# A change to a kernel

A Trainium2 kernel in Tile. Each change is traced through the code before it is run; then its result is given, and at the end why.

## The inputs

From the reference program:

~~~python
D_MODEL = 1024
BATCH = 1
SEQ = 1024
DEPTH = 1
DEC_BATCH = 8
DEC_SEQ = 1
PAST_LEN = 8192
PAGE_SIZE = 128
LRU_WIDTH = D_MODEL
LRU_BLOCKS = 16
LRU_BLOCK = LRU_WIDTH // LRU_BLOCKS
CONV_W = 4
LRU_C = 8.0
N_HEADS = 16
N_KV = 4
HEAD_DIM = D_MODEL // N_HEADS
GROUP = N_HEADS // N_KV
WINDOW = 128
Q_W = N_HEADS * HEAD_DIM
KV_W = N_KV * HEAD_DIM
N_MEM = 256
N_XHEADS = 4
XHEAD_DIM = D_MODEL // N_XHEADS
XW = N_XHEADS * XHEAD_DIM
N_BRANCH = 3
D_FF = -(-8 * D_MODEL // (3 * 256)) * 256
LN_EPS = 1e-5
ALPHA = (2 * DEPTH) ** 0.25
BETA = (8 * DEPTH) ** -0.25
COL_WIDTHS = (LRU_WIDTH, LRU_WIDTH, Q_W, KV_W, KV_W, XW, N_BRANCH * D_MODEL)
SPLIT_IDX = [int(c) for c in np.cumsum(COL_WIDTHS)[:-1]]
IN_COLS = int(sum(COL_WIDTHS))
kernel_name = "hybrid_rglru_swa_memxattn_decode_step"
_drawn_inputs = setup_inputs
def setup_inputs(seed: int = 0) -> dict:
    key = jax.random.key(seed)
    ks = iter(jax.random.split(key, 40))
    nrm = lambda shape, s=1.0: jax.random.normal(next(ks), shape, jnp.float32) * s
    L = DEPTH
    a_init = jax.random.uniform(next(ks), (L, LRU_WIDTH), jnp.float32, 0.9, 0.999)
    return {
        "x_prompt": nrm((BATCH, SEQ, D_MODEL)),
        "x_sample": nrm((DEC_BATCH, DEC_SEQ, D_MODEL)),
        "state_conv": nrm((L, DEC_BATCH, CONV_W - 1, LRU_WIDTH)),
        "state_h": nrm((L, DEC_BATCH, LRU_WIDTH)),
        "cache_win_k": nrm((L, DEC_BATCH, WINDOW, N_KV, HEAD_DIM)),
        "cache_win_v": nrm((L, DEC_BATCH, WINDOW, N_KV, HEAD_DIM)),
        "cache_mem_k": nrm((L, DEC_BATCH, N_MEM, N_XHEADS, XHEAD_DIM)),
        "cache_mem_v": nrm((L, DEC_BATCH, N_MEM, N_XHEADS, XHEAD_DIM)),
        "mem_prompt": nrm((BATCH, N_MEM, D_MODEL)),
        "w_mem_kv": nrm((L, D_MODEL, 2 * XW), D_MODEL ** -0.5),
        "w_in": nrm((L, D_MODEL, IN_COLS), D_MODEL ** -0.5),
        "b_gates": nrm((L, N_BRANCH, D_MODEL), 0.02),
        "conv_w": nrm((L, CONV_W, LRU_WIDTH), CONV_W ** -0.5),
        "conv_b": nrm((L, LRU_WIDTH), 0.02),
        "lru_wa": nrm((L, LRU_BLOCKS, LRU_BLOCK, LRU_BLOCK), LRU_BLOCK ** -0.5),
        "lru_ba": nrm((L, LRU_WIDTH), 0.02),
        "lru_wx": nrm((L, LRU_BLOCKS, LRU_BLOCK, LRU_BLOCK), LRU_BLOCK ** -0.5),
        "lru_bx": nrm((L, LRU_WIDTH), 0.02),
        "lru_lambda": jnp.log(a_init) - jnp.log1p(-a_init),
        "sinks": nrm((L, N_HEADS), 0.5),
        "w_branch": nrm((L, N_BRANCH, D_MODEL, D_MODEL), D_MODEL ** -0.5),
        "w_out": nrm((L, D_MODEL, D_MODEL), BETA * D_MODEL ** -0.5),
        "ln1_g": 1.0 + nrm((L, D_MODEL), 0.02),
        "ln1_b": nrm((L, D_MODEL), 0.02),
        "w_gate_up": nrm((L, D_MODEL, 2 * D_FF), D_MODEL ** -0.5),
        "w_down": nrm((L, D_FF, D_MODEL), BETA * D_FF ** -0.5),
        "ln2_g": 1.0 + nrm((L, D_MODEL), 0.02),
        "ln2_b": nrm((L, D_MODEL), 0.02),
    }
def setup_inputs(seed=0):
    import zlib
    import numpy as np
    out = dict(_drawn_inputs(seed))
    spreads = {}
    factors = {'b_gates': 37.608,
     'lru_ba': 8.0,
     'lru_bx': 7.369,
     'sinks': 30.685,
     'ln1_g': 2.716,
     'ln1_b': 2.797,
     'ln2_g': 7.88,
     'ln2_b': 8.752}
    for name, (base, spread) in spreads.items():
        noise = np.random.default_rng([zlib.crc32(name.encode()), seed]).standard_normal(out[name].shape)
        drawn = base * np.exp(spread * noise) if base else spread * noise
        out[name] = __import__('jax').numpy.asarray(drawn.astype(out[name].dtype))
    for name, factor in factors.items():
        out[name] = (out[name] * factor).astype(out[name].dtype)
    return out
~~~

## The kernel

This version passes the check below. Parts that the changes do not touch are left out, as marked.

~~~python
import math
from collections import deque
from contextlib import ExitStack
from functools import partial
from itertools import chain
import concourse.bass as bass
import concourse.tile as tile
from concourse import mybir
F32 = mybir.dt.float32
F32R = mybir.dt.float32r
AF = mybir.ActivationFunctionType
ALU = mybir.AluOpType
AX = mybir.AxisListType
PSUM = bass.MemoryType.PSUM
DRAM = bass.MemoryType.DRAM
P = 128
D = 1024
KT = D // P
TP = 1024
NB = 8
T = TP + NB
CH = ((0, 384), (384, 384), (768, 264))
# ... lines 23 to 32 stand in the diff
QS = 272
UNITS = (
    ("xq", 0), ("lru", 0), ("gate", 0), ("xq", 1), ("lru", 1), ("gate", 1), ("xq", 2), ("lru", 2), ("gate", 2),
    ("xq", 3), ("lru", 3), ("gate", 3), ("k", 0), ("lru", 4), ("v", 0), ("q", 0), ("lru", 5), ("gate", 4),
# ... lines 37 to 42 stand in the diff
NEG = -1.0e30
GELU_C = math.sqrt(2.0 / math.pi)
GELU_A = math.sqrt(0.044715)
V_BG, V_CW, V_CB, V_BA, V_BX, V_LAM = 0, 24, 56, 64, 72, 80
V_G1, V_B1, V_G2, V_B2, V_SNK, V_SNKD, V_EPS, V_N = 88, 96, 104, 112, 120, 136, 137, 138
class Builder:
    def __init__(self, ctx, tc, io):
        self.nc = tc.nc
        self.tc = tc
        self.io = io
        self.ctx = ctx
    def slot(self, kind, c, name, which, n=None):
        tag = f"{kind}{c}"
        return self.slots[which].tile([P, n or CH[c][1]], F32R, tag=tag, name=name, bufs=8)
    def bank(self, tag, name):
        return self.psum.tile([P, 512], F32, tag=tag, name=name, bufs=BANKS[tag])
    def split(self, hi, lo, src):
        ins = self.nc.scalar.copy(hi, src).ins
        self.nc.vector.tensor_sub(lo, src, hi.bitcast(F32))
        return ins
    def split_scaled(self, hi, lo, src, scale):
        nc = self.nc
        nc.scalar.mul(hi, src, scale)
        nc.vector.scalar_tensor_tensor(lo, src, scale, hi.bitcast(F32), op0=ALU.mult, op1=ALU.subtract)
    def half_raw(self, src, n, name):
        r = self.wpool.tile([P, D // 2], F32, tag="raw", name=name, bufs=6)
        self.last_load = self.nc.sync.dma_start(r[:, :n], src).ins
        return r
# ... lines 71 to 73 left out
    def weights(self, src, n, name):
        out = []
        for e, o in enumerate(range(0, n, D // 2)):
            nh = min(D // 2, n - o)
            raw = self.half_raw(src[:, o:o + nh], nh, f"{name}r{e}_")
            hi, lo = self.half_pair(f"{name}{e}_")
            self.last_split = self.split(hi[:, :nh], lo[:, :nh], raw[:, :nh])
            out += [(hi[:, i:i + P], lo[:, i:i + P]) for i in range(0, nh, P)]
        return out
    def mm3(self, ps, terms, closes=True):
        nc = self.nc
        last = len(terms) - 1
        for i, ((sh, sl), (mh, ml)) in enumerate(terms):
            nc.tensor.matmul(ps, sh, mh, start=i == 0, stop=False)
            nc.tensor.matmul(ps, sh, ml, start=False, stop=False)
            self.last_mm = nc.tensor.matmul(ps, sl, mh, start=False, stop=closes and i == last).ins
    def mm_tile(self, w, act, c, name, tag="mm", nk=KT):
        n = CH[c][1]
        ps = self.bank(tag, name)
        self.mm3(ps[:, :n], [(w[k], act[k][c]) for k in range(nk)])
        return ps[:, :n]
    def load_branch(self, br, c):
        act = self.act.setdefault(br, [[None] * 3 for _ in range(KT)])
        t0, n = CH[c]
        for k in range(KT):
            hi, lo = (self.slot(e, c, f"b{br}{e}{k}_{c}", br == "s") for e in "HL")
            self.nc.sync.dma_start(lo.bitcast(F32), self.scr[br][:, k, t0:t0 + n])
            self.split(hi, lo, lo.bitcast(F32))
            act[k][c] = (hi, lo)
    def setup(self):
        nc, ctx, tc, io = self.nc, self.ctx, self.tc, self.io
        self.cst = ctx.enter_context(tc.tile_pool(name="cst", bufs=1))
        self.psum = ctx.enter_context(tc.tile_pool(name="psum", bufs=1, space=PSUM))
        self.dram = ctx.enter_context(tc.tile_pool(name="scr", bufs=1, space=DRAM))
        self.ident = self.cst.tile([P, P], F32, name="ident")
        self.ones = self.cst.tile([P, P], F32R, name="ones")
# ... lines 110 to 116 stand in the diff
        nc.sync.dma_start(self.ident, io["cst"][:, 0:P])
    def zt(self, name):
        return self.z.tile([P, T], F32, tag="z", name=name, bufs=9)
    def x_quarter(self, kh, th, p):
        t = self.zt(f"x{kh}{th}{p}")
        self.x_loaded = self.nc.sync.dma_start(t, self.io["xQ"][kh, 2 * th + p]).ins
        return t
    def combos(self, load, quarter):
        nc = self.nc
        ts = [[None] * 7, [None] * 7]
        for i in reversed(range(7)):
            for p in range(2):
                ts[p][i] = tuple(self.tp.tile([P, 4, QS], F32R, tag="t", name=f"t{e}{i}_{p}", bufs=28) for e in "hl")
        raw, t = [{}, {}], [{}, {}]
        def keep(i, p, src, sign=1.0):
            hi, lo = (a[:, :, :QN] for a in ts[p][i])
            src = src.rearrange("p (k n) -> p k n", k=4)
            if sign < 0:
                self.split_scaled(hi, lo, src, sign)
            else:
                self.split(hi, lo, src)
        def fetch(*where):
            for p in range(2):
                for kh, th in where:
                    raw[p][kh, th] = self.x_quarter(kh, th, p)
# ... lines 142 to 171 left out
    def fast_load(self, u, src0, src1):
        h = D // 2
        st = {"raw": [[None, None], [None, None]], "u": u}
        def load(*halves):
            for j, e in halves:
                src = (src0, src1)[j]
                st["raw"][j][e] = self.half_raw(src[:, e * h:(e + 1) * h], h, f"ur{u}_{j}{e}")
        st["load"] = load
        return st
    def fast_quarter(self, st, i):
        nc, ((a11, a12), (a21, a22)), u = self.nc, st["raw"], st["u"]
        if i in (1, 2, 4, 5):
            src = self.w1.tile([P, D // 2], F32, tag="sum", name=f"us{u}_{i}", bufs=3)
            a, b = {1: (a21, a22), 2: (st.get(1), a11), 4: (a11, a21), 5: (st.get(2), a12)}[i]
            nc.vector.tensor_add(src, a, b)
            st[i] = src
        else:
            src = {0: a11, 3: a12, 6: a22}[i]
        hi, lo = self.half_pair(f"u{u}_{i}")
        self.split(hi, lo, src)
        st["q", i] = hi, lo
    def fast_product(self, st, i, p, ts, ps, opens):
        nc = self.nc
        sh, sl = st["q", i]
        th, tl = ts[p][i]
        mm = partial(nc.tensor.matmul, ps, skip_group_check=not opens)
        for k in range(4):
            w, xh, xl = slice(k * P, (k + 1) * P), th[:, k, :QN], tl[:, k, :QN]
# ... lines 200 to 202 left out
    def fast_step(self, st, i, ts, finish):
        nc, u = self.nc, st["u"]
        cols = lambda th, p: slice(HT * th + QN * p, HT * th + QN * (p + 1))
        small = lambda tag, p: self.w1.tile([P, QN], F32, tag=tag, name=f"{tag}{u}_{p}", bufs=2)
# ... lines 207 to 224 left out
                nc.vector.tensor_add(st["za"][:, cols(0, p)], c, st["s", 0, p])
            elif i == 4:
                nc.vector.scalar_tensor_tensor(st["zb"][:, cols(1, p)], b, -1.0, st["s", 1, p], op0=ALU.mult,
                                               op1=ALU.subtract)
            elif i == 5:
                nc.vector.tensor_add(st["za"][:, cols(1, p)], d, st["s", 2, p])
# ... lines 231 to 240 left out
        nc, io, tc = self.nc, self.io, self.tc
# ... lines 242 to 246 left out
        self.side, self.pumped = (deque(), deque()), 0
        n = len(UNITS)
        finish = [Finish(self, kind, j) for kind, j in UNITS]
        st = {}
        def load(u):
            a, b = finish[u].rows
            st[u] = self.fast_load(u, io["win"][a], io["win"][b])
            if u:
                st[u]["load"]((0, 0), (0, 1), (1, 0), (1, 1))
# ... lines 256 to 262 left out
        todo = [(u, i) for u in range(n) for i in range(7)]
        ahead = 3
# ... lines 265 to 280 left out
        hi = self.zt(f"hi_{name}{m}")
        zp, hp = z[:, :TP], hi[:, :TP]
        nc.scalar.mul(hp.bitcast(F32R), zp, scale)
        nc.vector.scalar_tensor_tensor(zp.bitcast(F32R), zp, scale, hp, op0=ALU.mult, op1=ALU.subtract)
# ... lines 285 to 287 left out
        nc, io = self.nc, self.io
# ... lines 289 to 308 left out
        nc, io = self.nc, self.io
# ... lines 310 to 317 left out
        nc, io = self.nc, self.io
# ... lines 319 to 341 left out
        for tt, ps in enumerate(pv):
# ... lines 343 to 407 left out
        last = None
# ... lines 409 to 422 left out
    def win_load(self, kv):
        nc, ph = self.nc, self.ph
        rows = lambda i: slice((i % 2) * 64, (i % 2) * 64 + 64)
# ... lines 426 to 431 left out
            st = ph.tile([P, TP], F32R, tag="st", name=f"st{kv}_{g}", bufs=6)
# ... lines 433 to 438 left out
    def win_scores(self, kv, ops, b):
        nc = self.nc
        nk = 2 if b else 1
        n = nk * P
        k0 = max(b - 1, 0) * P
        msk = self.mask[:, 256 - n:]
        ks, q, _ = ops
        snk = self.nsnk[:, 4 * kv:4 * kv + 4]
        st = self.sm.tile([P, 12], F32, tag="bst", name=f"bst{kv}_{b}", bufs=4)
        p = self.ph.tile([P, 4, 257], F32, tag="p", name=f"bp{kv}_{b}", bufs=3)
        pg = [p[:, g, :n] for g in range(4)]
# ... lines 450 to 472 left out
    def win_values(self, kv, ops, b, pg):
        nc = self.nc
        nk, vs = len(range(max(b - 1, 0), b + 1)), ops[2]
# ... lines 476 to 486 left out
        for i in range(2):
            ob = self.ph.tile([64, 256], F32, tag="ob", name=f"bob{kv}_{b}_{i}", bufs=4)
            o = ov[:, i * 256:(i + 1) * 256]
            nc.scalar.copy(ob, o[64:128, :])
            nc.vector.tensor_add(ob, o[0:64, :], ob)
            dst = self.scr["s"][:, 2 * kv + i, b * P:(b + 1) * P].rearrange("(e d) t -> d e t", e=2)
            nc.sync.dma_start(dst, ob.rearrange("p (e t) -> p e t", e=2))
    def windows(self, fill):
        self.mask = self.ph.tile([P, 256], F32, tag="mask", name="mask", bufs=1)
        self.nc.sync.dma_start(self.mask, self.io["cst"][:, P:P + 256])
        nxt, last = self.win_load(0), None
        fill(2)
        for kv in range(4):
            ops = nxt
            for b in range(8):
                pg = self.win_scores(kv, ops, b)
                if last:
                    fill(1)
                    self.win_values(*last)
                last = kv, ops, b, pg
                if b == 4 and kv < 3:
                    nxt = self.win_load(kv + 1)
        fill(1)
        self.win_values(*last)
    def product(self, step, br, m, c, wb, gate):
        nc = self.nc
# ... lines 513 to 528 stand in the diff
        ops = {}
        for m, c in order:
            if m == 0 and (c or br != "s"):
                self.load_branch(br, c)
            if c == 0:
                gate = self.gp.tile([P, T], F32, tag="gate", name=f"gt{br}{m}", bufs=2)
                nc.sync.dma_start(gate, self.scr["g"][:, 8 * n_ + m, :])
                ops[m] = self.weights(self.io["wbr"][8 * n_ + m], D, f"wb{br}{m}"), gate
            self.product(step, br, m, c, *ops[m])
            yield
    def lru_consts(self):
        nc = self.nc
        lam = self.vec[:, V_LAM:V_LAM + KT]
# ... lines 542 to 544 left out
        e, z, z2, acc, t = (w[:, 24 + 8 * i:32 + 8 * i] for i in range(5))
        self.nsnk = self.cst.tile([P, 16], F32, name="nsnk")
        nc.vector.tensor_scalar_mul(self.nsnk, self.vec[:, V_SNK:V_SNK + 16], -1.0)
        self.hbg = self.cst.tile([P, 24], F32, name="hbg")
        nc.vector.tensor_scalar_mul(self.hbg, self.vec[:, V_BG:V_BG + 24], 0.5)
        nc.vector.tensor_scalar_mul(self.hba, self.vec[:, V_BA:V_BA + 8], 0.5)
        nc.vector.tensor_scalar_mul(self.hbx, self.vec[:, V_BX:V_BX + 8], 0.5)
        nc.vector.scalar_tensor_tensor(t, lam, -1.0, lam, op0=ALU.mult, op1=ALU.max)
        nc.scalar.activation(e, t, AF.Exp, scale=-1.0)
# ... lines 554 to 563 left out
        nc.vector.scalar_tensor_tensor(t, acc, 2.0, t, op0=ALU.mult, op1=ALU.add)
# ... lines 565 to 567 left out
    def lru_setup(self):
        self.scv = self.cst.tile([P, KT, 3, NB], F32, name="scv")
        self.scvo = self.cst.tile([P, KT, 3, NB], F32, name="scvo")
        self.sh = self.cst.tile([P, KT, NB], F32, name="sh")
# ... lines 572 to 578 left out
        nc, io = self.nc, self.io
# ... lines 580 to 583 left out
    def lru(self, m, xr, yr):
        nc, io, vec = self.nc, self.io, self.vec
# ... lines 586 to 591 left out
        nc.scalar.activation(xc, xr, AF.Identity, bias=col(V_CB), scale=cw[3])
# ... lines 593 to 601 left out
        wgh, wgl = (self.z.tile([P, 256], F32R, tag=f"wg{e}", name=f"wg{e}{m}", bufs=1) for e in "hl")
        self.split(wgh, wgl, wr)
        a, ti = self.zt(f"tr{m}"), self.zt(f"ti{m}")
        for c, (t0, n) in enumerate(THIRDS):
            xch, xcl = (self.z.tile([P, n], F32R, tag=f"xc{e}", name=f"xc{e}{m}_{c}", bufs=1) for e in "hl")
# ... lines 607 to 615 left out
        th = self.zt(f"th{m}")
        nc.scalar.activation(th, a, AF.Tanh, bias=sp2, scale=sp2)
        yield
        nc.scalar.activation(a, a, AF.Exp, bias=sp4n, scale=sp4n)
        yield
        sq = self.zt(f"sq{m}")
        nc.scalar.activation(sq, th, AF.Sqrt)
        stt(th, a, 1.0, th, op0=ALU.add, op1=ALU.mult)
        yield
        stt(sq, a, 1.0, sq, op0=ALU.add, op1=ALU.mult)
        nc.gpsimd.tensor_scalar(a, th, -1.0, 1.0, op0=ALU.mult, op1=ALU.add)
        yield
        stt(ti, ti, 0.5, sq, op0=ALU.mult, op1=ALU.mult)
# ... lines 629 to 636 left out
        nc.scalar.activation(g, yr, AF.Square, scale=GELU_A)
        yield
        stt(g, g, 1.0, yr, op0=ALU.add, op1=ALU.mult)
        nc.scalar.activation(g, g, AF.Tanh, scale=GELU_C)
# ... lines 641 to 643 left out
        stt(g, sq, 0.5, g, op0=ALU.mult, op1=ALU.mult)
# ... lines 645 to 647 left out
        rows = self.sm.tile([NB, 256], F32, tag="drow", name=f"drow_{name}{m0}", bufs=1)
        ps = self.bank("o", f"drt_{name}{m0}")
# ... lines 650 to 654 left out
        nc, io, ph = self.nc, self.io, self.dp
# ... lines 656 to 671 left out
        ps = self.bank("o", f"dct{h}")
# ... lines 673 to 675 left out
        st = self.sm.tile([P, 8], F32, tag="cst", name=f"dcst{h}", bufs=4)
# ... lines 677 to 708 left out
        nc, io, dp = self.nc, self.io, self.dp
        krow = dp.tile([NB, 256], F32, tag="krow", name="krow", bufs=1)
        ps = self.bank("mm", "dkt")
# ... lines 712 to 732 left out
    def dec_win_softmax(self):
        nc, dp = self.nc, self.dp
        ps = self.bank("mm", "dst")
        nc.tensor.transpose(ps[:, :P], self.dec_sc, self.ident)
        pr = dp.tile([P, P], F32, tag="dsp", name="dsp", bufs=1)
        st = self.sm.tile([P, 8], F32, tag="cst", name="dsst", bufs=4)
        snk = self.vec[:, V_SNKD:V_SNKD + 1]
# ... lines 740 to 742 left out
        nc.scalar.activation(pr, ps[:, :P], AF.Exp, bias=st[:, 0:1], scale=1.0, accum_out=st[:, 1:2])
        nc.scalar.activation(st[:, 2:3], snk, AF.Exp, bias=st[:, 0:1], scale=1.0)
# ... lines 745 to 747 left out
        ps = self.bank("mm", "dpt")
        nc.tensor.transpose(ps[:, :P], pr, self.ident)
        nc.scalar.copy(self.dec_sc, ps[:, :P])
    def dec_win_values(self):
        nc, io, dp = self.nc, self.io, self.dp
        out = self.bank("mm", "dso")[:, :P]
        for b in range(NB):
            vv = dp.tile([P, 256], F32, tag="dk", name=f"dsv{b}", bufs=2)
            nc.sync.dma_start(vv, io["cwv"][b])
            nc.sync.dma_start(vv[0:1, :], self.vd[b:b + 1, :])
            for j in range(2):
                o = slice(b * 16 + 8 * j, b * 16 + 8 * j + 8)
                nc.tensor.matmul(out[:, o], vv[:, j * P:(j + 1) * P], self.dec_sc[:, o], start=True, stop=True)
# ... lines 761 to 812 stand in the diff
        for m in range(KT):
            nc.vector.scalar_tensor_tensor(r[m], r[m], self.vec[:, gcol + m:gcol + m + 1], rs, op0=ALU.mult,
                                           op1=ALU.mult)
            emit(m, r[m])
    def norm_step(self):
        if self.norm is not None:
            with self.tc.issue_after(self.last_mm):
                next(self.norm, None)
# ... lines 821 to 835 stand in the diff
            if m == 1:
                nc.vector.tensor_add(s1, r[0], r[1])
            elif m:
                nc.vector.tensor_add(s1, s1, r[m])
            if m:
                nc.gpsimd.tensor_add(s2, s2, sq)
        for m in range(KT):
            ps = product(m, last=m < LATE)
            if m in NORM_AT:
                self.norm_step()
# ... lines 846 to 854 stand in the diff
                with self.tc.issue_after(self.last_mm):
                    c0 = self.bank("o", "c0")[:, :n]
# ... lines 857 to 863 stand in the diff
        nc.tensor.matmul(e1, ones, s1, start=True, stop=False)
# ... lines 865 to 871 stand in the diff
        nc.scalar.activation(rs, rs, AF.Sqrt, bias=self.vec[:, V_EPS:V_EPS + 1])
        for m in range(KT):
            (nc.vector if m < 3 else nc.gpsimd).tensor_sub(r[m], r[m], mu)
        nc.vector.reciprocal(rs, rs)
        self.norm_step()
# ... lines 877 to 980 stand in the diff
        self.wpool = self.ctx.enter_context(pool("wpool"))
# ... lines 982 to 993 stand in the diff
                        next(jobs, None)
                with pool("ph1") as self.ph, pool("dp2") as self.dp:
# ... lines 996 to 1010 stand in the diff
        base, step = {"xq": (28, 1), "q": (16, 1), "k": (24, 1), "v": (26, 1), "gate": (36, 1), "lru": (0, 8)}[kind]
        first = base + (j if kind == "lru" else 2 * j)
        self.rows = first, first + step
    def late(self, dst, ps):
        nc, b = self.b.nc, self.b
        if self.kind == "gate":
            m = 2 * self.j + 1
            nc.scalar.activation(dst, ps, AF.Tanh, bias=b.hbg[:, m:m + 1], scale=-0.5)
        else:
            nc.scalar.mul(dst, ps, -1.0)
    def done(self, za, zb):
        nc, b, io, j = self.b.nc, self.b, self.b.io, self.j
        if self.kind == "gate":
            for z, m in ((za, 2 * j), (zb[:, HT:], 2 * j + 1)):
                nc.scalar.activation(z, z, AF.Tanh, bias=b.hbg[:, m:m + 1], scale=0.5)
            for e, z in enumerate((za, zb)):
                nc.sync.dma_start(b.scr["g"][:, 2 * j + e, :], z)
        elif self.kind == "lru":
            b.side[0].append(b.lru(j, za, zb))
        elif self.kind == "v":
            b.side[0].append(b.v_rows((za, zb)))
        else:
            scale = {"xq": 1.0 / 16.0, "q": 0.125, "k": 1.0}[self.kind]
            sign = -1.0 if self.kind == "q" else 1.0
# ... lines 1035 to 1054 left out
def _pack(i):
# ... lines 1056 to 1062 left out
    def cols(v):
# ... lines 1064 to 1074 left out
    o["wbr"] = np.concatenate([mtiles(f["w_branch"][0, n]) for n in range(3)], axis=0)
    o["wout"] = mtiles(f["w_out"][0])
    o["wgu"] = mtiles(f["w_gate_up"][0])
    o["wdn"] = mtiles(f["w_down"][0])
# ... lines 1079 to 1113 left out
    return tuple(np.ascontiguousarray(a) for a in outs)
def _program():
    import concourse.bacc as bacc
    nc = bacc.Bacc("TRN2", target_bir_lowering=False, num_devices=1, dynamic_dma_scratch_size=1024)
    io = {n: nc.dram_tensor(n, s, F32, kind="ExternalInput").ap() for n, s in _INS.items()}
    io.update({n: nc.dram_tensor(n, s, F32, kind="ExternalOutput").ap() for n, s in _OUTS.items()})
# ... lines 1120 to 1128 left out
~~~

## The check

Each version is built for the chip and then run in the instruction-level simulator with its race detector on. The run must end, and the outputs must be finite and agree with the reference within bounds. A version can fail by a data race, a semaphore race, a deadlock, NaN or inf, wrong values, a read of memory that it has not written, or a refusal by the build. The simulator fills memory that was never written with NaN and refuses most reads of bytes that still belong to an earlier tile. Tile gives a tile its slot at its first write; tiles of one tag take their slots in the order in which the code first writes them, while other ready work may be reordered; a deadlock over slots is found when the kernel is built. The race detector takes semaphore waits and drains, with what follows from them, as order. Queue order serves between TensorE's matmuls and transposes, except in the row-tile case below; on another engine it does not order a compute instruction's write after an earlier compute instruction's read, whatever the distance. It also counts as data races, when nothing orders them, two engines on one PSUM bank and 32-partition quadrant, reads included; two matmuls from different row tiles of one tiling mode into one bank and quadrant; and two Pool instructions in which different Q7 cores both read or both write the same 16 partitions, the cores being counted from each operand's start partition. A wait on an engine's compute instruction covers its earlier compute instructions. Most reads of SBUF or PSUM bytes last written under another tensor's name are refused, padding included.

## Change 1, to the kernel above

~~~diff
--- before.py
+++ after.py
@@ -23,10 +23,9 @@
 NM = 256
 NF = 22
 DEC_AT = (1, 2, 4)
-FPARTS = ((0, 8), (8, 7), (15, 7))
+FIRST = 6
 NORM_AT = (0, 3)
 LATE = 4
-LAST_CH = ((0, 0, 384), (1, 0, 384), (2, 0, 264))
 BANKS = {"mm": 3, "s": 2, "t": 2, "o": 1}
 HT = T // 2
 QN = T // 4
@@ -37,6 +36,8 @@
     ("q", 1), ("lru", 6), ("gate", 5), ("q", 2), ("lru", 7), ("gate", 6), ("q", 3), ("gate", 7), ("gate", 8),
     ("gate", 9), ("gate", 10), ("gate", 11),
 )
+GROUPS = 2
+ENTRIES = ((0, (0,)), (1, (0,)), (0, (1,)), (1, (1,))) + tuple((f, (0, 1)) for f in range(2, NF))
 THIRDS = ((0, 344), (344, 344), (688, 344))
 ALPHA = 2.0 ** 0.25
 LN_EPS = 1e-5
@@ -110,7 +111,7 @@
         self.vec = self.cst.tile([P, V_N], F32, name="vec")
         nc.vector.memset(self.ones.bitcast(F32), 1.0 / D)
         self.shift = self.cst.tile([P, P], F32R, name="shift")
-        nc.vector.memset(self.shift.bitcast(F32), -2.0 / 256)
+        nc.vector.memset(self.shift.bitcast(F32), -1.0 / 256)
     def load_consts(self):
         nc, io = self.nc, self.io
         nc.sync.dma_start(self.vec, io["vec"])
@@ -513,16 +514,17 @@
         t0, n = CH[c]
         ps = self.mm_tile(wb, self.act[br], c, f"br{br}{m}_{c}")
         t = gate[:, t0:t0 + n]
-        dst = self.M[m][:, t0:t0 + n]
-        if step == 0:
-            nc.vector.scalar_tensor_tensor(dst, t, 1.0, ps, op0=ALU.add, op1=ALU.mult)
-            return
-        nc.vector.scalar_tensor_tensor(t, t, 1.0, ps, op0=ALU.add, op1=ALU.mult)
-        nc.vector.tensor_add(dst, dst, t)
-        if step == 2:
-            hi, lo = (self.slot(e, c, f"m{e}{m}_{c}", 0) for e in "HL")
-            self.split(hi, lo, dst)
-            self.merged[m][c] = (hi, lo)
+        if step:
+            nc.vector.scalar_tensor_tensor(t, t, 1.0, ps, op0=ALU.add, op1=ALU.mult)
+        for g in range(GROUPS):
+            a, b = max(t0, g * HT), min(t0 + n, (g + 1) * HT)
+            if a >= b:
+                continue
+            dst = self.H[g][:, m, a - g * HT:b - g * HT]
+            if step:
+                nc.vector.tensor_add(dst, dst, gate[:, a:b])
+            else:
+                nc.vector.scalar_tensor_tensor(dst, gate[:, a:b], 1.0, ps[:, a - t0:b - t0], op0=ALU.add, op1=ALU.mult)
     def branch(self, step, br):
         nc, n_ = self.nc, "asc".index(br)
         order = [(m, c) for c in range(3) for m in range(2)] + [(m, c) for m in range(2, KT) for c in range(3)]
@@ -761,52 +763,106 @@
         res = dp.tile([P, KT, NB], F32, tag="dout", name="dout", bufs=1)
         self.dec_heads(res, out.rearrange("p (b j e g) -> p b j e g", b=NB, j=2, e=2), False)
         nc.sync.dma_start(self.scr["s"][:, :, TP:T], res)
-    def resident(self, src, nk, name, which):
-        nc = self.nc
-        raws = [self.half_raw(src[:, o:min(o + 512, nk * P)], min(512, nk * P - o), f"{name}r{o}")
-                for o in range(0, nk * P, 512)]
+    def wide(self, name):
+        return self.arena.tile([P, HT], F32R, tag="u", name=name, bufs=56)
+    def temp(self, name):
+        return self.late.tile([P, HT], F32, tag="w", name=name, bufs=9)
+    def load_rows(self, src, name):
+        hi, lo = self.wide(f"{name}h"), self.wide(f"{name}l")
+        self.nc.sync.dma_start(lo.bitcast(F32), src)
+        self.split(hi, lo, lo.bitcast(F32))
+        return hi, lo
+    def streamed(self, src, nk, acts, pss):
+        nc = self.nc
+        for k0 in range(0, nk, 4):
+            n = min(4, nk - k0)
+            w = self.weights(src[:, k0 * P:(k0 + n) * P], n * P, f"sw{self.seq()}_")
+            for c, ps in enumerate(pss):
+                for j, (sh, sl) in enumerate(w):
+                    k = k0 + j
+                    mh, ml = acts[k][c]
+                    nc.tensor.matmul(ps, sh, mh, start=k == 0, stop=False)
+                    nc.tensor.matmul(ps, sh, ml, start=False, stop=False)
+                    self.last_mm = nc.tensor.matmul(ps, sl, mh, start=False, stop=self.closes and k == nk - 1).ins
+    def seq(self):
+        self.count += 1
+        return self.count
+    def pieces(self, pair):
+        return [tuple(a[:, c * QN:(c + 1) * QN] for a in pair) for c in range(2)]
+    def branch_group(self, g):
+        nc, io = self.nc, self.io
+        cols = slice(g * HT, (g + 1) * HT)
+        acts = [self.pieces(self.load_rows(self.scr["s"][:, k, cols], f"bs{g}_{k}")) for k in range(KT)]
+        merged = []
+        for m in range(KT):
+            gate = self.temp(f"gts{g}_{m}")
+            nc.sync.dma_start(gate, self.scr["g"][:, 8 + m, cols])
+            pss = [self.bank("mm", f"brs{g}_{m}_{c}")[:, :QN] for c in range(2)]
+            self.streamed(io["wbr"][8 + m], KT, acts, pss)
+            if m in NORM_AT:
+                self.norm_step()
+            for c, ps in enumerate(pss):
+                t = gate[:, c * QN:(c + 1) * QN]
+                nc.vector.scalar_tensor_tensor(t, t, 1.0, ps, op0=ALU.add, op1=ALU.mult)
+            dst = self.H[g][:, m, :]
+            (nc.gpsimd if m < 6 else nc.vector).tensor_add(dst, dst, gate)
+            hi, lo = self.wide(f"mh{g}_{m}"), self.wide(f"ml{g}_{m}")
+            self.split(hi, lo, dst)
+            merged.append(self.pieces((hi, lo)))
+        return merged
+    def out_group(self, g, merged, between):
+        nc, io = self.nc, self.io
+        cols = slice(g * HT, (g + 1) * HT)
+        rs = [self.H[g][:, m, :] for m in range(KT)]
+        s1 = self.temp(f"o1s{g}")
+        for m in range(KT):
+            xr = self.temp(f"xres{g}_{m}")
+            nc.sync.dma_start(xr, io["xT"][:, m, cols])
+            nc.scalar.mul(xr, xr, ALPHA)
+            pss = [self.bank("mm", f"op{g}_{m}_{c}")[:, :QN] for c in range(2)]
+            self.streamed(io["wout"][m], KT, merged, pss)
+            for c, ps in enumerate(pss):
+                o = slice(c * QN, (c + 1) * QN)
+                nc.vector.scalar_tensor_tensor(rs[m][:, o], ps, 0.5, xr[:, o], op0=ALU.mult, op1=ALU.add)
+            self.add_up(s1, rs, m, nc.gpsimd if m < 6 else nc.vector)
+            between(m)
+        def emit(m, v):
+            nc.scalar.activation(v, v, AF.Identity, bias=self.vec[:, V_B1 + m:V_B1 + m + 1])
+        self.norm_start(self.layer_norm(rs, s1, V_G1, emit, f"n1{g}"))
+    def add_up(self, s1, rs, m, eng):
+        if m == 1:
+            eng.tensor_add(s1, rs[0], rs[1])
+        elif m > 1:
+            eng.tensor_add(s1, s1, rs[m])
+    def col_mean(self, s, n, name):
+        nc = self.nc
+        hi, lo = (self.late.tile([P, HT], F32R, tag=f"l{e}", name=f"{name}{e}", bufs=1)[:, :n] for e in "hl")
+        self.split(hi, lo, s)
         out = []
-        for c in range(3):
-            k0, k1 = 3 * c, min(3 * c + 3, nk)
-            n = (k1 - k0) * P
-            hi, lo = (self.slot(e, c, f"{name}{e}{c}", which, n) for e in "HL")
-            for e, raw in enumerate(raws):
-                a, b = max(k0, 4 * e), min(k1, 4 * e + 4)
-                if a < b:
-                    o = slice((a - k0) * P, (b - k0) * P)
-                    self.split(hi[:, o], lo[:, o], raw[:, (a - 4 * e) * P:(b - 4 * e) * P])
-            out += [(hi[:, i * P:(i + 1) * P], lo[:, i * P:(i + 1) * P]) for i in range(k1 - k0)]
+        for c in range(0, n, QN):
+            ps = self.bank("ot"[c // QN], f"{name}p{c}")[:, :QN]
+            nc.tensor.matmul(ps, self.ones, hi[:, c:c + QN], start=True, stop=False)
+            nc.tensor.matmul(ps, self.ones, lo[:, c:c + QN], start=False, stop=True)
+            out.append((slice(c, c + QN), ps))
         return out
-    def mm_res(self, w, act, c, name, tag="mm"):
-        n = CH[c][1]
-        ps = self.bank(tag, name)
-        self.mm3(ps[:, :n], [(w[k], act[k][c]) for k in range(len(w))])
-        return ps[:, :n]
-    def col_mean(self, s, n, name):
-        nc = self.nc
-        hi = self.ph.tile([P, 384], F32R, tag="lh", name=f"{name}h", bufs=1)[:, :n]
-        lo = self.ph.tile([P, 384], F32R, tag="ll", name=f"{name}l", bufs=1)[:, :n]
-        self.split(hi, lo, s)
-        ps = self.bank("o", f"{name}p")[:, :n]
-        nc.tensor.matmul(ps, self.ones, hi, start=True, stop=False)
-        nc.tensor.matmul(ps, self.ones, lo, start=False, stop=True)
-        return ps
-    def layer_norm(self, c, r, s1, gcol, emit, name, late=False):
-        nc, ph = self.nc, self.ph
+    def layer_norm(self, r, s1, gcol, emit, name, late=False):
+        nc = self.nc
         n = r[0].shape[1]
         yield
-        mu = self.col_mean(s1, n, f"{name}mu{c}")
-        s2 = ph.tile([P, 384], F32, tag="s2", name=f"{name}s2{c}", bufs=1)[:, :n]
+        mu = self.temp(f"{name}mu")[:, :n]
+        for o, ps in self.col_mean(s1, n, f"{name}m"):
+            nc.scalar.copy(mu[:, o], ps)
+        s2 = self.temp(f"{name}s2")[:, :n]
         for m in range(KT):
             nc.vector.tensor_sub(r[m], r[m], mu)
-            sq = s2 if m == 0 else ph.tile([P, 384], F32, tag="sq", name=f"{name}sq{c}_{m}", bufs=2)[:, :n]
+            sq = s2 if m == 0 else self.temp(f"{name}sq{m}")[:, :n]
             nc.scalar.activation(sq, r[m], AF.Square)
             if m:
                 nc.vector.tensor_add(s2, s2, sq)
         yield
-        var = self.col_mean(s2, n, f"{name}va{c}")
-        rs = ph.tile([P, 384], F32, tag="rs", name=f"{name}rs{c}", bufs=1)[:, :n]
-        nc.scalar.activation(rs, var, AF.Sqrt, bias=self.vec[:, V_EPS:V_EPS + 1])
+        rs = self.temp(f"{name}rs")[:, :n]
+        for o, ps in self.col_mean(s2, n, f"{name}v"):
+            nc.scalar.activation(rs[:, o], ps, AF.Sqrt, bias=self.vec[:, V_EPS:V_EPS + 1])
         if late:
             yield
         nc.vector.reciprocal(rs, rs)
@@ -821,15 +877,183 @@
     def norm_start(self, norm):
         self.norm = norm
         next(norm)
+    def h_combos(self, p):
+        nc = self.nc
+        out = self.ht[p] = [[] for _ in range(7)]
+        x = lambda kh, th, j: self.H[p][:, 4 * kh + 2 * j:4 * kh + 2 * j + 2, th * QN:(th + 1) * QN]
+        t3 = lambda t: t.rearrange("p (k n) -> p k n", k=2)
+        def keep(i, src, sign=1.0):
+            hi, lo = (self.wide(f"h{e}{p}_{i}_{len(out[i])}") for e in "hl")
+            (self.split if sign > 0 else partial(self.split_scaled, scale=sign))(t3(hi), t3(lo), src)
+            out[i].append((hi, lo))
+        def combine(op, name, a, b, eng):
+            t = t3(self.temp(f"{name}{p}"))
+            eng.tensor_tensor(t, a, b, op)
+            return t
+        t2 = [None] * 2
+        d = [None] * 2
+        for j in range(2):
+            keep(0, x(0, 0, j))
+        for j in range(2):
+            keep(1, combine(ALU.subtract, f"t1{j}", x(0, 0, j), x(0, 1, j), nc.gpsimd))
+            yield
+        for j in range(2):
+            d[j] = combine(ALU.subtract, f"t3{j}", x(1, 1, j), x(0, 1, j), nc.vector)
+            t2[j] = combine(ALU.add, f"t2{j}", d[j], x(0, 0, j), nc.vector)
+            keep(2, t2[j], -1.0)
+            yield
+        for j in range(2):
+            keep(3, x(1, 0, j))
+        yield
+        for j in range(2):
+            keep(4, d[j])
+        yield
+        for j in range(2):
+            keep(5, x(1, 1, j))
+        yield
+        for j in range(2):
+            keep(6, combine(ALU.subtract, f"t4{j}", t2[j], x(1, 0, j), nc.gpsimd))
+    def ffn_step(self, st, i, ps_of, names):
+        nc, f = self.nc, st["u"]
+        small = lambda tag, p: self.late.tile([P, QN], F32, tag=tag, name=f"{tag}{names}_{p}", bufs=2)
+        lo_, hi_ = slice(0, QN), slice(QN, HT)
+        for p in ps_of:
+            if i == 0:
+                st["b", p] = self.bank("mm", f"fb{names}_{p}")[:, :QN]
+            elif i == 1:
+                st["d", p] = self.bank("t", f"fd{names}_{p}")[:, :QN]
+            elif i == 3:
+                st["c", p] = self.bank("s", f"fc{names}_{p}")[:, :QN]
+                st["za", p] = self.temp(f"fza{names}_{p}")
+            b, c, d = st.get(("b", p)), st.get(("c", p)), st.get(("d", p))
+            ps = {0: b, 1: d, 2: b, 3: c, 4: b, 5: d, 6: b}[i]
+            opens = i in (0, 1, 3)
+            sh, sl = st["q", i]
+            mm = partial(nc.tensor.matmul, ps, skip_group_check=not opens)
+            for k in range(4):
+                w, o = slice(k * P, (k + 1) * P), slice((k % 2) * QN, (k % 2 + 1) * QN)
+                xh, xl = (a[:, o] for a in self.ht[p][i][k // 2])
+                mm(sh[:, w], xh, start=opens and k == 0, stop=False)
+                mm(sh[:, w], xl, start=False, stop=False)
+                self.last_mm = mm(sl[:, w], xh, start=False, stop=k == 3).ins
+            za = st.get(("za", p))
+            if i in (0, 1, 2):
+                st["s", i, p] = small(("p1s", "p5s", "u2s")[i], p)
+                if i == 1:
+                    nc.scalar.mul(st["s", i, p], ps, 0.5)
+                else:
+                    nc.scalar.copy(st["s", i, p], ps)
+            elif i == 3:
+                nc.vector.tensor_add(za[:, lo_], c, st["s", 0, p])
+            elif i == 4:
+                st["zb", p] = small("zb", p)
+                nc.vector.scalar_tensor_tensor(st["zb", p], b, -0.5, st["s", 1, p], op0=ALU.mult, op1=ALU.subtract)
+            elif i == 5:
+                nc.vector.tensor_add(za[:, hi_], d, st["s", 2, p])
+                t = st["t", p] = self.temp(f"ft{names}_{p}")
+                nc.scalar.activation(t, za, AF.Tanh, scale=0.5)
+                nc.vector.scalar_tensor_tensor(t, t, 1.0, za, op0=ALU.add, op1=ALU.mult)
+                nc.vector.tensor_mul(t[:, hi_], t[:, hi_], st["zb", p])
+            else:
+                t = st["t", p]
+                nc.vector.scalar_tensor_tensor(t[:, lo_], b, -0.5, t[:, lo_], op0=ALU.mult, op1=ALU.mult)
+                nc.sync.dma_start(self.scr["f"][:, f, p * HT:(p + 1) * HT], t)
+    def gate_up(self):
+        io = self.io
+        n = len(ENTRIES)
+        st = {}
+        def load(e):
+            f = ENTRIES[e][0]
+            st[e] = self.fast_load(f, io["wgu"][f], io["wgu"][NF + f])
+            st[e]["load"]((0, 0), (0, 1), (1, 0), (1, 1))
+        load(0)
+        todo = [(e, i) for e in range(n) for i in range(7)]
+        ahead = 3
+        for v, j in todo[:ahead]:
+            self.fast_quarter(st[v], j)
+        rows = [[None] * 2 for _ in range(NF)]
+        wanted = deque((k, g) for g in range(2) for k in range(FIRST))
+        for k, (e, i) in enumerate(todo):
+            if i == 1 and e + 1 < n:
+                load(e + 1)
+            if k + ahead < len(todo):
+                v, j = todo[k + ahead]
+                self.fast_quarter(st[v], j)
+            self.ffn_step(st[e], i, ENTRIES[e][1], str(e))
+            if e == 0 and i in NORM_AT:
+                self.norm_step()
+            if (e, i) == (0, 4):
+                for _ in self.h_combos(1):
+                    pass
+            if e == n - 1 and i < 6:
+                for _ in range(2):
+                    r, g = wanted.popleft()
+                    rows[r][g] = self.down_rows(r, g)
+            if i == 6:
+                del st[e]
+        return rows
+    def down_rows(self, f, g):
+        return self.pieces(self.load_rows(self.scr["f"][:, f, g * HT:(g + 1) * HT], f"fg{f}_{g}"))
+    def down(self, rows):
+        nc, io = self.nc, self.io
+        self.norm = None
+        def accumulate(m, f0, f1, quarters, first, tag):
+            pss = [self.bank(tag[c % len(tag)], f"d{f0}_{m}_{q}")[:, :QN] for c, q in enumerate(quarters)]
+            acts = [[rows[f][q // 2][q % 2] for q in quarters] for f in range(f0, f1)]
+            self.streamed(io["wdn"][m][:, f0 * P:f1 * P], f1 - f0, acts, pss)
+            for q, ps in zip(quarters, pss):
+                a = self.H[q // 2][:, m, (q % 2) * QN:(q % 2 + 1) * QN]
+                if first:
+                    nc.vector.scalar_tensor_tensor(a, a, ALPHA, ps, op0=ALU.mult, op1=ALU.add)
+                else:
+                    nc.vector.tensor_add(a, a, ps)
+        pending = deque((f, g) for g in range(2) for f in range(FIRST, NF))
+        def fetch(n):
+            for _ in range(n):
+                if pending:
+                    f, g = pending.popleft()
+                    rows[f][g] = self.down_rows(f, g)
+        for m in range(KT):
+            fetch(2)
+            accumulate(m, 0, FIRST, (0, 1, 2, 3), True, ("mm", "s"))
+        s1 = self.temp("o2s0")
+        rs = [self.H[0][:, m, :] for m in range(KT)]
+        def emitter(t0, n):
+            def emit(m, v, scale=1.0):
+                nc.scalar.activation(v, v, AF.Identity, bias=self.vec[:, V_B2 + m:V_B2 + m + 1], scale=scale)
+                nc.sync.dma_start(io["o_y"][:, m, t0:t0 + n], v)
+            return emit
+        for m in range(KT):
+            fetch(2)
+            accumulate(m, FIRST, NF, (0, 1), False, ("mm", "s"))
+            self.add_up(s1, rs, m, nc.gpsimd if m < 6 else nc.vector)
+        fetch(len(pending))
+        self.norm_start(self.layer_norm(rs, s1, V_G2, emitter(0, HT), "n20"))
+        rs = [self.H[1][:, m, :QN] for m in range(KT)]
+        s1 = self.temp("o2s1")[:, :QN]
+        for m in range(KT):
+            accumulate(m, FIRST, NF, (2,), False, (("mm", "s")[m % 2],))
+            if m in NORM_AT:
+                self.norm_step()
+            self.add_up(s1, rs, m, nc.vector)
+        self.norm_start(self.layer_norm(rs, s1, V_G2, emitter(HT, QN), "n21", True))
+        rs = [self.H[1][:, m, QN:] for m in range(KT)]
+        def product(m, last=True):
+            ps = self.bank(("mm", "s")[m % 2], f"dl{m}")[:, :QN]
+            self.closes = last
+            self.streamed(io["wdn"][m][:, FIRST * P:], NF - FIRST, [[rows[f][1][1]] for f in range(FIRST, NF)], [ps])
+            self.closes = True
+            return ps
+        self.last_layer_norm(QN, rs, product, V_G2, emitter(HT + QN, QN))
     def last_layer_norm(self, n, r, product, gcol, emit):
-        nc, ph = self.nc, self.ph
+        nc = self.nc
         ones = self.ones.bitcast(F32)
-        tile_ = lambda tag, name, bufs, dt=F32: ph.tile([P, 384], dt, tag=tag, name=name, bufs=bufs)[:, :n]
-        s1, s2 = tile_("s1", "ls1", 1), tile_("s2", "ls2", 1)
-        hi, lo = (ph.tile([P, n], F32R, tag=f"c0{e}", name=f"c0{e}", bufs=1) for e in "hl")
+        tile_ = lambda name: self.temp(name)[:, :n]
+        s1, s2 = tile_("ls1"), tile_("ls2")
+        hi, lo = (self.late.tile([P, n], F32R, tag=f"l{e}", name=f"c0{e}", bufs=1) for e in "hl")
         e1, e2 = self.bank("t", "le1")[:, :n], self.bank("t", "le2")[:, :n]
         def account(m):
-            sq = s2 if m == 0 else tile_("sq", f"lsq{m}", 2)
+            sq = s2 if m == 0 else tile_(f"lsq{m}")
             nc.scalar.activation(sq, r[m], AF.Square)
             if m == 7:
                 return sq
@@ -846,9 +1070,9 @@
             if m >= LATE:
                 nc.tensor.matmul(ps, self.shift, hi, start=False, stop=False)
                 nc.tensor.matmul(ps, self.shift, lo, start=False, stop=True)
-            nc.vector.scalar_tensor_tensor(r[m], ps, 0.5, r[m], op0=ALU.mult, op1=ALU.add)
+            nc.vector.tensor_add(r[m], ps, r[m])
             if m == 1:
-                s = tile_("xres", "lc0", 3)
+                s = tile_("lc0")
                 nc.vector.tensor_add(s, r[0], r[1])
                 self.split(hi, lo, s)
             elif m == LATE - 1:
@@ -857,7 +1081,7 @@
                     nc.tensor.matmul(c0, self.shift, hi, start=True, stop=False)
                     nc.tensor.matmul(c0, self.shift, lo, start=False, stop=True)
                 for k in range(LATE):
-                    nc.vector.scalar_tensor_tensor(r[k], c0, 0.5, r[k], op0=ALU.mult, op1=ALU.add)
+                    nc.vector.tensor_add(r[k], c0, r[k])
                     account(k)
             elif m >= LATE:
                 sq = account(m)
@@ -865,7 +1089,7 @@
         nc.tensor.matmul(e2, ones, s2, start=True, stop=False)
         nc.tensor.matmul(e1, ones, r[7], start=False, stop=True)
         nc.tensor.matmul(e2, ones, sq, start=False, stop=True)
-        mu, rs = tile_("xres", "lmu", 3), tile_("gt", "lrs", 3)
+        mu, rs = tile_("lmu"), tile_("lrs")
         nc.scalar.activation(rs, e1, AF.Square)
         nc.scalar.copy(mu, e1)
         nc.vector.tensor_sub(rs, e2, rs)
@@ -877,104 +1101,12 @@
         for m in range(KT):
             nc.vector.tensor_mul(r[m], r[m], rs)
             emit(m, r[m], self.vec[:, gcol + m:gcol + m + 1])
-    def out_proj(self, merged):
-        nc, io, ph = self.nc, self.io, self.ph
-        self.accs = [self.acc.tile([P, T], F32, tag="acc", name=f"acc{m}", bufs=8) for m in range(KT)]
-        h = [[None] * 3 for _ in range(KT)]
-        self.norm = None
-        w = [None] * KT
-        for c, (t0, n) in enumerate(CH):
-            s1 = ph.tile([P, 384], F32, tag="s1", name=f"o1s{c}", bufs=1)[:, :n]
-            rs = []
-            for m in range(KT):
-                if c == 0:
-                    w[m] = self.resident(io["wout"][m], KT, f"wo{m}", 1)
-                ps = self.mm_res(w[m], merged, c, f"op{m}_{c}", tag=("mm", "s")[m % 2])
-                if m in NORM_AT:
-                    self.norm_step()
-                xr = ph.tile([P, 384], F32, tag="xres", name=f"xres{m}_{c}", bufs=3)[:, :n]
-                nc.sync.dma_start(xr, io["xT"][:, m, t0:t0 + n])
-                nc.scalar.mul(xr, xr, ALPHA)
-                r = self.accs[m][:, t0:t0 + n]
-                nc.vector.scalar_tensor_tensor(r, ps, 0.5, xr, op0=ALU.mult, op1=ALU.add)
-                if m == 1:
-                    nc.vector.tensor_add(s1, rs[0], r)
-                elif m > 1:
-                    nc.vector.tensor_add(s1, s1, r)
-                rs.append(r)
-            def emit(m, v, c=c):
-                bias = self.vec[:, V_B1 + m:V_B1 + m + 1]
-                hi, lo = (self.slot(e, c, f"h{e}{m}_{c}", 0) for e in "HL")
-                nc.scalar.activation(hi, v, AF.Identity, bias=bias)
-                nc.vector.scalar_tensor_tensor(lo, v, bias, hi.bitcast(F32), op0=ALU.add, op1=ALU.subtract)
-                nc.gpsimd.tensor_scalar(v, v, bias, ALPHA, op0=ALU.add, op1=ALU.mult)
-                h[m][c] = (hi, lo)
-            self.norm_start(self.layer_norm(c, rs, s1, V_G1, emit, "n1"))
-        return h
-    def ffn(self, h):
-        nc, io, ph = self.nc, self.io, self.ph
-        def gate_up(f, c, wg, wu, j):
-            t0, n = CH[c]
-            pg = self.mm_tile(wg, h, c, f"fg{f}_{c}", tag=("s", "t")[c % 2])
-            self.norm_step()
-            t = ph.tile([P, 384], F32, tag="gt", name=f"ft{f}_{c}", bufs=3)[:, :n]
-            nc.scalar.activation(t, pg, AF.Tanh, scale=0.5)
-            nc.vector.scalar_tensor_tensor(t, t, 1.0, pg, op0=ALU.add, op1=ALU.mult)
-            pu = self.mm_tile(wu, h, c, f"fu{f}_{c}")
-            nc.vector.tensor_mul(t, t, pu)
-            hi, lo = (self.slot(e, c, f"g{e}{f}_{c}", 1) for e in "HL")
-            self.split(hi, lo, t)
-            g[j][c] = (hi, lo)
-        for p, (f0, nf) in enumerate(FPARTS):
-            g = [[None] * 3 for _ in range(nf)]
-            todo = []
-            for j in range(nf):
-                f = f0 + j
-                wg = self.weights(io["wgu"][f], D, f"wfg{f}")
-                wu = self.weights(io["wgu"][NF + f], D, f"wfu{f}")
-                for c in range(3):
-                    gate_up(f, c, wg, wu, j)
-            if p < 2:
-                for m in range(KT):
-                    w = self.weights(io["wdn"][m][:, f0 * P:(f0 + nf) * P], nf * P, f"wd{p}_{m}")
-                    for c, (t0, n) in enumerate(CH):
-                        ps = self.mm_tile(w, g, c, f"d{p}_{m}_{c}", nk=nf)
-                        a = self.accs[m][:, t0:t0 + n]
-                        nc.vector.scalar_tensor_tensor(a, ps, 0.5, a, op0=ALU.mult, op1=ALU.add)
-        w, self.norm = [None] * KT, None
-        for i, (c, off, n) in enumerate(LAST_CH):
-            t0 = CH[c][0] + off
-            rs = [self.accs[m][:, t0:t0 + n] for m in range(KT)]
-            gi = [(hi[:, off:off + n], lo[:, off:off + n]) for hi, lo in (g[k][c] for k in range(nf))]
-            def product(m, last=True, i=i, n=n, gi=gi):
-                ps = self.bank(("mm", "s")[m % 2], f"dl{m}_{i}")[:, :n]
-                self.mm3(ps, [(w[m][k], gi[k]) for k in range(nf)], last)
-                return ps
-            def emit(m, v, scale=1.0, t0=t0, n=n):
-                nc.scalar.activation(v, v, AF.Identity, bias=self.vec[:, V_B2 + m:V_B2 + m + 1], scale=scale)
-                nc.sync.dma_start(io["o_y"][:, m, t0:t0 + n], v)
-            if i == len(LAST_CH) - 1:
-                self.last_layer_norm(n, rs, product, V_G2, emit)
-                break
-            s1 = ph.tile([P, 384], F32, tag="s1", name=f"o2s{i}", bufs=1)[:, :n]
-            for m, r in enumerate(rs):
-                if i == 0:
-                    w[m] = self.resident(io["wdn"][m][:, f0 * P:(f0 + nf) * P], nf, f"wdl{m}", 0)
-                ps = product(m)
-                if m in NORM_AT:
-                    self.norm_step()
-                nc.vector.scalar_tensor_tensor(r, ps, 0.5, r, op0=ALU.mult, op1=ALU.add)
-                if m == 1:
-                    nc.vector.tensor_add(s1, rs[0], r)
-                elif m > 1:
-                    nc.vector.tensor_add(s1, s1, r)
-            self.norm_start(self.layer_norm(i, rs, s1, V_G2, emit, "n2", i == len(LAST_CH) - 2))
     def build(self):
         nc, tc, io = self.nc, self.tc, self.io
         self.setup()
         self.sm = self.ctx.enter_context(tc.tile_pool(name="sm", bufs=4))
         shapes = {"c": [P, KT, T], "s": [P, KT, T], "a": [P, KT, T], "g": [P, 24, T], "xq": [P, KT, 2, TP],
-                  "q": [P, KT, 2, TP], "k": [P, 2, 2, TP], "v": [P, 8, 512]}
+                  "q": [P, KT, 2, TP], "k": [P, 2, 2, TP], "v": [P, 8, 512], "f": [P, NF, T]}
         self.scr = {b: self.dram.tile(n, F32, name=f"scr_{b}") for b, n in shapes.items()}
         self.cdec = self.cst.tile([P, KT, NB], F32, name="cdec")
         pool = lambda name, side="left": tc.tile_pool(name=name, bufs=1, side=side, reuse_waits="tile")
@@ -982,12 +1114,12 @@
         self.ctx.enter_context(pool("edge", "right")).tile([P, 8], F32, name="edge")
         with pool("tp", "right") as self.tp, pool("w1") as self.w1, pool("z") as self.z, pool("dp1") as self.dp:
             self.project()
-        self.act, self.merged = {}, [[None] * 3 for _ in range(KT)]
-        with pool("acc") as self.acc, pool("slots0", "right") as slots0:
-            self.slots = [slots0]
-            self.M = [self.acc.tile([P, T], F32, tag="acc", name=f"M{m}", bufs=8) for m in range(KT)]
-            with ExitStack() as gp:
-                self.gp = gp.enter_context(pool("gp"))
+        self.act = {}
+        self.count, self.closes, self.norm = 0, True, None
+        with pool("acc") as acc:
+            self.H = [acc.tile([P, KT, HT], F32, name=f"H{g}") for g in range(GROUPS)]
+            with pool("slots0", "right") as slots0, pool("gp") as self.gp:
+                self.slots = [slots0]
                 jobs = chain(self.branch(0, "a"), self.branch(1, "c"))
                 def fill(n):
                     for _ in range(n):
@@ -996,15 +1128,19 @@
                     self.mem_attention(fill)
                 with pool("ph2") as self.ph:
                     self.windows(fill)
-                with ExitStack() as late:
-                    self.slots.append(late.enter_context(pool("slots1", "right")))
-                    self.load_branch("s", 0)
-                    fill(4)
-                    for _ in self.branch(2, "s"):
-                        pass
-                    gp.close()
-                    with pool("ph5") as self.ph:
-                        self.ffn(self.out_proj(self.merged))
+                for _ in jobs:
+                    pass
+            with pool("late") as self.late, pool("arena", "right") as self.arena:
+                self.w1 = self.late
+                self.ht = [None, None]
+                merged = self.branch_group(0)
+                self.out_group(0, merged, lambda m: None)
+                merged = self.branch_group(1)
+                combos = self.h_combos(0)
+                self.out_group(1, merged, lambda m: next(combos, None))
+                for _ in combos:
+                    pass
+                self.down(self.gate_up())
 class Finish:
     def __init__(self, b, kind, j):
         self.b, self.kind, self.j = b, kind, j
~~~

### Trace

1. Diff inventory.
- Constants: `FPARTS` and `LAST_CH` go; `FIRST`, `GROUPS`, `ENTRIES` come. `shift` becomes -1/256.
- `product`: writes `self.H[g]`, two [128, 8, 516] tiles, in place of `M`.
- New helpers: `wide` (arena tag "u", 56 slots of 516 fp32), `temp` (late tag "w", 9 slots), `load_rows`, `streamed`, `branch_group`, `out_group`.
- `col_mean`: tags "lh" and "ll", bufs=1, banks "o" and "t" in pieces of 258.
- `layer_norm`: temps.
- `h_combos`, `ffn_step`, `gate_up`, `down`: seven-product FFN through DRAM scratch "f".
- `last_layer_norm`: temps; its `hi, lo` move from tags "c0h"/"c0l" to `tag=f"l{e}"`, bufs=1; the 0.5 factors go.
- `build`: pools "late" and "arena" replace slots1 and ph5.

2. `product` splits at 516. For c=0 the columns are 0..384, g=0 only. For c=1 (384..768), g=0 gets 384..516 and g=1 gets 0..252. For c=2 (768..1032), g=1 gets 252..516. Every column of H is written at step 0 before the adds of step 1. Branch "s" moves to `branch_group`, gate rows 8+m, the same index as `8 * n_ + m` with n_=1. Closed.

3. Do the seven products give gate and up? Take a11, a12 as the gate halves and a21, a22 as the up halves. The weights are a11, a21+a22, the sum of those two, a12, a11+a21, weight 2 plus a12, and a22. The x side is x00, x00-x01, -(x11-x01+x00), x10, x11-x01, x11, t2-x10. With the second row taken as negative this is Winograd's form. Bank b is P1, then U2, then U3, then -up for the first quarter. At i=3 `za[:, lo_]` is P2+P1; at i=5 the high part is P5+P3+U2, the gate. `zb` is -0.5(U3+P5) = 0.5 up, since s1 was scaled by 0.5. At i=6, -0.5·b gives 0.5 up. With t = (1+tanh)·gate, the product is silu·up at full scale, so `down` without 0.5 is right. ALPHA is applied once, under `first`, and emit no longer applies it. The shift of -1/256 over two row tiles subtracts their mean with no 0.5. Values close.

4. Are the arena slots enough? `branch_group` holds 16 activation and 16 merged tiles. Beside merged(1), 16 tiles, `h_combos(0)` takes 28: 44. `h_combos(1)` takes 28 more once merged(1) is dead: 56 exactly. In the last entry each step frees 8 tiles (two j, two of hi/lo, two p) and the next loads take 4. In `down`, 12 early rows hold 24 tiles and 16 group-0 rows hold 32: 56. In the second pass group-1 loads take the 24 freed slots through m=5; the last 8 tiles wait for the group-0 rows to die at m=7. Those products need only group-0 rows and streamed weights in another tag, so ready weight loads can proceed. Closed.

5. Combos and temps. `out_group(1)` calls `next(combos)` eight times against seven yields, so combination 6 runs at m=7. Live "w" tiles there: s1, xr, d0, d1, both t2 and one transient, seven, under nine. The group-0 norm has ended by m=3 of `branch_group(1)`, before `h_combos(0)` reads H[0]. The group-1 norm steps at i=0 and i=3 of entry 0, and `h_combos(1)` runs after i=4; entry 0 uses only p=0. Ordered.

6. Banks in the FFN: b holds "mm" from i=0 to i=6 for two p, of 3; d holds both "t"; c holds both "s" from i=3. The group-1 norm's `col_mean` takes "t" for its second piece at i=0, before d is first written at i=1. The one at i=3 of entry 0 wants "t" while d of p=0 holds one of two banks. Closed.

7. The shared tags "lh"/"ll" in the tail. `down` starts norm n21 with late=True and then calls `last_layer_norm`. The generator's points are: start, yield; mean, yield; variance `col_mean`, late yield; rest. `norm_start` reaches the first. NORM_AT = (0, 3), so the mean comes at m=0 and the variance at m=3.

8. By hand in `last_layer_norm`. At m=0 the mean's hi/lo take the one slot of "lh" and "ll"; its matmuls into "o" read them and they are free. At m=1 `self.split(hi, lo, s)` first writes the c0 pair, which takes both slots. Its readers are the c0 matmuls at m=3 and `nc.tensor.matmul(ps, self.shift, hi, ...)` at m=4..7. So those slots are held until the product of m=7 has ended.

9. At m=3 the code runs `self.norm_step()` before the c0 block. It calls `self.col_mean(s2, n, ...)`, whose split first writes a new "lh" tile. That needs the c0 pair released. Its matmuls then write a bank of tag "o", and BANKS["o"] is 1. Only after it does the code take `c0 = self.bank("o", "c0")`. Tiles of one tag are first written in code order, so c0's matmul must follow the variance bank's first write and its release.

10. Can reordering break this? The chain is: the variance split waits for the c0 pair's release; that release waits for the c0 matmuls, which read `hi` and `lo`; those wait for bank "o" behind the variance tile; the variance tile's first write waits for the variance split. Each edge is data or slot order. n is 258, so the variance uses only "o", not "t". Before the change the pair had its own tags "c0h"/"c0l", so the first edge did not exist. The cycle is closed.

11. Space. H is 33,024 bytes, arena 115,584, "w" 18,576, plus "sum", the small tags and the wpool. The bufs of `half_pair` are in omitted lines, so no total can be formed. Operands of the new GpSimd adds and subtractions are all in SBUF, and each new VectorE instruction has at most one PSUM input. The matmul outputs are 258 columns, inside a bank.

12. Weighing. Arithmetic, arena counts and FFN banks hold. The certain fault is the slot cycle between tag "lh"/"ll" and bank "o" at m=3 of the last layer norm. It lies on every schedule and would be found when the kernel is built, ahead of any simulated access. A refusal for space stays possible but unsupported by the printed lines. The forecast is a deadlock.

Verdict before the run: it deadlocks (chance of passing: 4 in 100).

### Result

The version deadlocked.

~~~text
DeadlockException: Deadlock detected!
Tile n21vh_25290 (needed by I-25292, InstTensorCopy from kernel.py::61) is waiting for a slot of tag 'lh' of pool 'late' (bufs=1); all of that tag's slots are held by c0h_24946.
If the tiles on a line above must be live at the same time, raise bufs= for their tag or give some of them another tag.
  line 1262, in kernel: nc = _program()
  line 1256, in _program: with tile.TileContext(nc) as tc, ExitStack() as ctx:
~~~

## Trying a fix

Steps 7 to 10 found this. `n21vh_25290` is the variance `hi` of step 9, and `c0h_24946` is the pair member of step 8 that holds the only slot of tag `lh`. Waiting I-25292 is its split copy. The faulty line is `tag=f"l{e}"` in `last_layer_norm`.

~~~diff
--- before.py
+++ after.py
@@ -1051,5 +1051,5 @@
         tile_ = lambda name: self.temp(name)[:, :n]
         s1, s2 = tile_("ls1"), tile_("ls2")
-        hi, lo = (self.late.tile([P, n], F32R, tag=f"l{e}", name=f"c0{e}", bufs=1) for e in "hl")
+        hi, lo = (self.late.tile([P, n], F32R, tag=tag, name=f"c0{tag}", bufs=2) for tag in ("p1s", "p5s"))
         e1, e2 = self.bank("t", "le1")[:, :n], self.bank("t", "le2")[:, :n]
         def account(m):
~~~

The c0 pair moves to tags `p1s` and `p5s`, both 258 fp32 wide with two slots and last used in `gate_up`. The variance split then finds `lh` and `ll` free, so bank `o` passes to c0. No space is added. About six `w` tiles live in the tail, under nine. Mixing F32 and F32R in a tag is a small risk; values or races that the deadlock hid are the larger one. Chance of passing: 80 in 100.

The patched version passed the check.

The run confirms that the pair must not share the one-slot `lh`/`ll` with the variance, and that F32 and F32R may share a tag here. It also clears the values and races the deadlock hid; the patched version was not run on a chip. The patch cures the fault and gives up no part of the change or overlap that the code shows. Tags of the pair's own would also break the cycle, at 2,064 bytes per partition before padding; whether they fit rests on left-out lines.

## Why change 1 failed

Tile first writes the tiles of one tag in code order, each waiting for a slot. A tile still to be read therefore cannot share a one-slot tag with a tile that the code first writes after it and whose bank its own readers wait behind. The original kernel had the same step order and the same single "o" bank, but its pair had tags of its own, `tag=f"c0{e}"`, so the first edge was missing.

On a chip. The build stops while the instructions are being ordered, so no program exists and nothing reaches a chip.

The trace in hindsight. The forecast was right, and by the true cause. Steps 8 to 10 decided it.

Step 5 is false in "Live "w" tiles there: s1, xr, d0, d1, both t2 and one transient, seven". At m=7 the eighth `next` runs combination 6. `keep(4, d[j])`, the last reader of d0 and d1, ran in the sixth, at m=5. The count there is s1, xr, both t2 and one transient: five, still under nine.

Step 11 rested on the left-out `half_pair` and formed no total. The bank edge of step 10 is not in the message, but removing the first edge alone let the build finish. The patched version passed with no space added, which settles what the failing version left open: the values of step 3 and the slot and bank counts.

To carry over. When a tile is moved onto a tag with no spare slot that interleaved code also uses, list the tile's readers and check whether any of them waits, through data or the slots of another tag, for that code's next tile of the same tag.
